# A change to a kernel

A Trainium2 kernel in raw Bass. Each change is traced through the code before it is run; then its result is given, and at the end why.

## The inputs

From the reference program:

~~~python
D_MODEL = 1024
BATCH = 1
SEQ = 512
DEPTH = 2
GRID_W = 64
CTX_LEN = 256
N_MIXERS = 2
RMS_EPS = 1e-6
RW_HEAD = 64
RW_WIDTH = D_MODEL
RW_HEADS = RW_WIDTH // RW_HEAD
W_LORA = 64
A_LORA = 64
RW_IN_COLS = 4 * RW_WIDTH + 2 * (W_LORA + A_LORA)
RW_MIX_COLS = 3 * RW_WIDTH + 2 * (W_LORA + A_LORA)
GN_EPS = 64e-5
DA_HEADS = 8
DA_HEAD = 64
DA_VHEAD = 2 * DA_HEAD
DA_QW = DA_HEADS * 2 * DA_HEAD
DA_VW = DA_HEADS * DA_VHEAD
DA_GW = DA_VW
DA_IN_COLS = 2 * DA_QW + DA_VW + DA_GW
SUBLN_EPS = 1e-5
ROPE_THETA = 10000.0
ROPE_FREQS = DA_HEAD // 4
Q_BLOCK = 128
N_A = (DEPTH + 1) // 2
N_B = DEPTH // 2
EPS = 1e-6
N_MOD = 9
GROUP_W = 256
MIX_W = 4 * GROUP_W
FNET_HEADS = 4
FNET_HD = GROUP_W // FNET_HEADS
MLA_HEADS = 4
QK_NOPE = 64
QK_ROPE = 32
AXIS_ROPE = QK_ROPE // 2
V_HD = 64
Q_RANK = 192
KV_RANK = 128
ROPE_BASE = 10000.0
SGU_HEADS = 4
SGU_HD = GROUP_W // SGU_HEADS
SGU_CHUNK = 128
POOL_WINDOWS = (2, 4, 8, 16)
POOL_GROUPS = len(POOL_WINDOWS)
D_FF = 2816
OFF_F = 0
def setup_inputs(seed=0):
    out = dict(first_inputs(seed))
    for name, value in second_inputs(seed + 1).items():
        if name != "x":
            out[name + "_2"] = value
    return out
def setup_inputs(seed=0):
    import zlib
    import numpy as np
    out = dict(_drawn_inputs(seed))
    spreads = {}
    factors = {'norm_g': 6.042,
     'rw_w2': 44.588,
     'rw_a0': 7.036,
     'rw_a2': 7.198,
     'rw_gn_g': 64.0,
     'rw_gn_b': 64.0,
     'da_qn': 42.377,
     'da_kn': 49.826,
     'da_lam': 8.0,
     'da_subln': 177.336,
     'ctx_2': 64.0,
     'c_ctx_2': 20.191,
     'g_ffn1_2': 21.368,
     'g_q_2': 200.0,
     'w_uq_2': 10.314,
     'g_kv_2': 200.0,
     'g_sgu_2': 29.208,
     'b_sgu_2': 200.0,
     's_pool_2': 22.52,
     'g_ffn2_2': 22.216,
     'rw_kk': 6.877,
     'b_ada_2': 8.0,
     'w13_ffn1_2': 4.157,
     'w2_ffn1_2': 4.194,
     'g_mix_2': 6.58,
     'w_in_2': 2.972,
     'w_fnet_2': 23.799,
     'w_ukv_2': 3.398,
     'w_sgu_2': 8.0,
     'w_pool_2': 8.0,
     'w_out_2': 2.939,
     'w13_ffn2_2': 4.161,
     'w2_ffn2_2': 4.17}
    for name, (base, spread) in spreads.items():
        noise = np.random.default_rng([zlib.crc32(name.encode()), seed]).standard_normal(out[name].shape)
        drawn = base * np.exp(spread * noise) if base else spread * noise
        out[name] = jnp.asarray(drawn.astype(out[name].dtype))
    for name, factor in factors.items():
        out[name] = (out[name] * factor).astype(out[name].dtype)
    return out
~~~

## The kernel

This version passes the check below. Parts that the changes do not touch are left out, as marked.

~~~python
import math
from contextlib import ExitStack
import concourse.bass as bass
import numpy as np
from concourse import mybir
from concourse.alu_op_type import AluOpType as ALU
F32 = mybir.dt.float32
F32R = mybir.dt.float32r
ACT = mybir.ActivationFunctionType
AX = mybir.AxisListType.X
P = 128
D = 1024
# ... lines 13 to 21 left out
D_FF = 2816
DA_HEADS = 8
FT = D_FF // P
# ... lines 25 to 104 left out
    out, at = {}, 0
# ... lines 106 to 121 left out
SIGNALS = (
# ... lines 123 to 131 left out
    "mix_table1_ready", "mix_table2_ready", "mix_table3_ready", "mix_w_ready", "mk_summed", "mla_out", "mn_done",
# ... lines 133 to 144 left out
SHARED = {
# ... lines 146 to 176 left out
    "da_hat_ready": "y_done",
    "da_normed_ready": "y2_done",
    "bonus_taken": "lam_exps",
    "pair_w_ready_r": "mix_table0_ready",
    "pair_w_ready_v": "mix_table1_ready",
    "pair_w_ready_g": "mix_table2_ready",
    "mk_copied": "lam_sums",
    "mk_masked": "lam_row",
    "rw_w_hi": "kv_copied",
    "rw_w_lo": "latents_copied",
    "rw_x_hi": "gelu_ready",
    "rw_x_lo": "pooled",
    "lora_tile_read": "gate_normed",
    "y_stashed": "mla_out",
    "y_back": "max_ready",
    "da_w_ready2": "am_done",
    "da_x_hi": "am_masked",
    "da_x_lo": "as_done",
    "da_w_hi": "as_ready",
    "da_w_lo": "block_ready",
    "da_x_lo_odd": "bonus_ready",
    "x_sums_made": "streams_ready",
    "x_sums_hi": "state_ready",
    "x_sums_lo": "scan_done",
    "w_sums_made": "t_ready",
    "products_copied": "x_ready",
    "products_added": "u_copied",
    "last_squares_added": "pads_zeroed",
    "last_tiles_done": "k_taken",
    "lora_w_hi": "q_taken",
    "lora_w_lo": "k_taken",
    "ada_w_ready2": "attn_ready",
    "ada_w_ready3": "attn_transposed",
# ... lines 210 to 215 stand in the diff
    def __init__(self, nc, stack, name):
        self.h = stack.enter_context(nc.semaphore(name))
        self.name, self.base, self.per = name, 1, 1
    def at(self, i, k):
        return self.per * i + (self.base + k)
class Chain:
    def __init__(self, eng, own, i=0, before=()):
        self.eng, self.own, self.i, self.count = eng, own, i, dict(before)
    def mark(self, ins, sig=None):
        sig = sig or self.own
        ins.then_inc(sig.h, 1)
        self.count[sig] = self.count.get(sig, 0) + 1
        return sig
    def __call__(self, ins, sig=None):
        sig = self.mark(ins, sig)
        self.eng.wait_ge(sig.h, sig.at(self.i, self.count[sig]))
    def end(self, before={}):
        for sig, n in self.count.items():
            n -= before.get(sig, 0)
            assert n == sig.per, f"{sig.name}: {n} a turn, stated {sig.per}"
class RowNorm:
    def __init__(self, K, C, at, buf, sum_banks, pair=False):
        self.K, self.C, self.at, self.buf, self.sum_banks, self.pair = K, C, at, [b[:, 0:C] for b in buf], sum_banks, pair
        self.parts = BOTH if C == T else ((0, C // 2), (C // 2, C // 2))
        self.adds = KT - 3 if pair else KT - 2
        sig = K.sig
        self.sq_ready, self.acc_ready, self.last_ready = sig("squares_ready"), sig("squares_added"), sig("last_squares_added")
        self.sum_done = sig("norm_sum_done")
        self.std_ready, self.rec_ready, self.rstd_done = sig("norm_std_ready"), sig("norm_rstd_ready"), sig("norm_rstd_broadcast")
        self.std, self.rec = K.small[:, 0:C // P], K.small[:, 8:8 + C // P]
    def tiles(self, p):
        c0, n = self.parts[p]
        return range(c0 // P, (c0 + n) // P)
# ... lines 249 to 278 left out
        at = self.sum_at(p) + t[0]
# ... lines 280 to 314 left out
class Kernel:
# ... lines 316 to 341 left out
    def mixer_buffers(self, scope, tag, wkv=False):
# ... lines 343 to 345 left out
        self.ring = self.sb(scope, f"weight_ring_{tag}", 2 * FT * 256)
# ... lines 347 to 358 left out
    def sig(self, name, per=1):
        s = self.signals[name]
        s.per = per
        return s
    def advance(self, turns, *sigs):
        for s in sigs:
            s.base += s.per * turns
# ... lines 366 to 369 left out
        at, n = self.const_at[name]
        return self.consts[:, at:at + n]
    def par(self, name):
        at, n = PARAM_AT[name]
# ... lines 374 to 377 left out
        out, at = [], 0
# ... lines 379 to 408 left out
        mm, tt = nc.tensor.matmul, nc.vector.tensor_tensor
        sig = self.sig
# ... lines 411 to 632 left out
    def linear(self, name, x, segs, gate, C_norm, norm_at, also):
        nc, PS, X = self.nc, self.PS, self.x3(self.X)
        C, G = segs[-1][0] + segs[-1][1], 4
        n_hn, n_ring, n_y = KT * T, 2 * FT * 256, KT * T
# ... lines 637 to 644 left out
        sig, mm = self.sig, nc.tensor.matmul
# ... lines 646 to 767 left out
    def ffn(self, layer, which, segs, m, gain, tag, following):
# ... lines 769 to 773 left out
        PLAIN, RING, GR = 2, 11, 6
        A11, A21, A12, A22, S1, S2, S4 = range(7)
        S3 = A21
        P1, P2, P5, P7, P6, P4, P3 = range(7)
        operand_of = (A11, A12, S1, S3, S2, A22, S4)
        bank_of = (0, 1, 2, 0, 0, 0, 2)
        units = []
        for u in range(FT):
            units.append(("g", u))
            if u % 4 == 0 and 4 <= u <= 16:
                units.append(("w", u // 4 - 1))
        units += [("w", 4), ("w", 5)]
        slots, loads, begin = [], [], {}
        for kind, u in units:
# ... lines 788 to 797 left out
        tiles_of = lambda c: range(4 * c, min(4 * c + 4, FT))
        order, held = [], []
        for kind, u in units:
# ... lines 801 to 803 left out
            elif kind == "g":
                order += [q + P1] + held + [q + P2, q + P6, q + P5, q + P7]
# ... lines 806 to 839 left out
        tt, stt, mm = nc.vector.tensor_tensor, nc.vector.scalar_tensor_tensor, nc.tensor.matmul
        bank = lambda b, n=H: PS[:, b * 512:b * 512 + n]
        spans = [(0, C)] if C <= 512 else [(0, H), (H, H)]
        sig = self.sig
# ... lines 844 to 847 left out
        whi, wlo, wsum, slot_done, out_done = sig("w_hi_ready0"), sig("w_lo_ready0"), sig("w_sums_made"), sig("tile_done0"), sig("group_out0")
        copied, u_made = sig("products_copied"), sig("products_added")
        sil_ready, g_ready, ghi, glo = sig("silu_a_ready0"), sig("g_full_ready0"), sig("g_hi_ready0"), sig("g_lo_ready")
        first_bank, at_bank = {}, 0
        for kind, u in units:
# ... lines 853 to 861 left out
        def raw(q):
# ... lines 863 to 866 left out
            b11, b12, b21, b22 = w[:, 0, 0:4], w[:, 1, 0:4], w[:, 0, 4:8], w[:, 1, 4:8]
            return (b11, b12, b21, b22)[part] if u < PLAIN else (b11, b21, b11, b12, b11, b21, b22)[part]
        with nc.Block() as block:
            @block.sync
            def _(sp):
                for n, (kind, u, j) in list(enumerate(loads))[2:]:
                    sp.wait_ge(wlo.h, wlo.at(0, last_slot[n - 2] + 1))
                    if kind == "g":
                        src = self.dram[f"w13_{which}"][layer, u // (FT // 2), u % (FT // 2)].rearrange("p k n -> p (k n)")
# ... lines 876 to 878 left out
                if following:
                    sp.wait_ge(wlo.h, wlo.at(0, Q))
# ... lines 881 to 883 left out
            def _(pe):
# ... lines 885 to 894 left out
                def plain_group(u):
# ... lines 896 to 899 left out
                    for k in range(KT):
                        if u == 0:
                            pe.wait_ge(lo_ready.h, lo_ready.at(0, k + 1))
                        if k % 4 == 0:
                            pe.wait_ge(wlo.h, wlo.at(0, q + 2 + k // 2))
# ... lines 905 to 910 left out
                def quarter(q):
                    _, u, part, _ = slots[q]
                    s, b, x = u - PLAIN, bank_no("g", u, bank_of[part]), operand_of[part]
                    first = part in (P1, P2, P5)
                    if part == P1:
                        take_bank(b, sil_ready, 2 * u + 2)
                    elif part == P2:
                        take_bank(b, u_made, 3 * s + 1)
                    elif part == P5:
                        take_bank(b, u_made, 3 * s + 3)
                    elif part == P3:
                        pe.wait_ge(u_made.h, u_made.at(0, 3 * s + 2))
                    else:
                        pe.wait_ge(copied.h, copied.at(0, 3 * s + {P6: 1, P7: 2, P4: 3}[part]))
# ... lines 925 to 928 left out
                    pe.wait_ge(wlo.h, wlo.at(0, q + 1))
# ... lines 930 to 933 left out
                def second(slot):
# ... lines 935 to 938 left out
                    pe.wait_ge(wlo.h, wlo.at(0, slot + 1))
# ... lines 940 to 977 left out
            def _(act):
                def split(q):
                    kind, u, part, n = slots[q]
                    made = {P5: 1, P7: 2, P6: 3, P4: 4}.get(part, 0) if kind == "g" and u >= PLAIN else 0
                    if made:
                        act.wait_ge(wsum.h, wsum.at(0, 4 * (u - PLAIN) + made))
# ... lines 984 to 1005 left out
                def copy_product(u, x):
                    nc.scalar.copy(x, bank(bank_no("g", u, 0))).then_inc(copied.h, 1)
                def after(n):
# ... lines 1009 to 1015 left out
                    elif strassen and part == P1:
# ... lines 1017 to 1022 left out
                    elif strassen and part == P6:
# ... lines 1024 to 1026 left out
                        act.wait_ge(u_made.h, u_made.at(0, s + 1))
# ... lines 1028 to 1071 left out
            def _(dve):
                def split(q):
# ... lines 1074 to 1077 left out
                    tt(SL[:, q % RING], raw(q), SH[:, q % RING].bitcast(F32), ALU.subtract).then_inc(wlo.h, 1)
                    if not strassen or part not in (P1, P2, P5, P7):
                        return
                    b11, b21, _, b12, _, _, b22 = [raw(begin[kind, u] + x) for x in range(7)]
                    out, x, y, made = {P1: (b11, b12, b11, 0), P2: (b12, b22, b12, 1), P5: (b11, b22, b11, 2), P7: (b21, b21, b11, 3)}[part]
                    dve.wait_ge(wlo.h, wlo.at(0, q + 1))
                    if made:
                        dve.wait_ge(wsum.h, wsum.at(0, s + made))
                    tt(out, x, y, ALU.subtract).then_inc(wsum.h, 1)
                def add_bank(u, x, b):
                    tt(x, bank(bank_no("g", u, b)), x, ALU.add).then_inc(u_made.h, 1)
# ... lines 1089 to 1117 left out
                def after(n):
# ... lines 1119 to 1134 left out
                    elif u >= PLAIN and part == P2:
                        done()
                        dve.wait_ge(copied.h, copied.at(0, s + 1))
                        add_bank(u, X1, 1)
                    elif u >= PLAIN and part == P7:
                        done()
                        dve.wait_ge(copied.h, copied.at(0, s + 3))
                        add_bank(u, X3, 2)
                    elif u >= PLAIN and part == P3:
                        done()
                        add_bank(u, X2, 2)
                        dve.wait_ge(u_made.h, u_made.at(0, s + 3))
# ... lines 1147 to 1190 left out
        norm.end()
        self.advance(1, gain_ready, half_ready)
        self.advance(KT, hat_ready, full_ready, hi_ready, lo_ready)
        self.advance(5, sums_made, sums_hi, sums_lo)
        self.advance((len(loads) + 1) // 2, w_ready[0])
        self.advance(len(loads) // 2, w_ready[1])
        self.advance(Q, whi, wlo)
        self.advance(Q - 1, slot_done)
        self.advance(1, last_done)
        self.advance(4 * (FT - PLAIN), wsum)
        self.advance(3 * (FT - PLAIN), u_made, copied)
        self.advance(2 * FT, sil_ready, g_ready)
        self.advance(FT, ghi, glo)
        self.advance(6 * KT + 1, out_done)
    def ffn_sevens(self, layer, which, m, gain, tag, following):
        nc, PS, X = self.nc, self.PS, self.x3(self.X)
        H, rstd_at = T // 2, 6 * 512
        parts = [(c, c0, n) for c, (c0, n) in enumerate(BOTH)]
        in_half = ([(0, 0, H)], [(0, H, LAT - H), (1, LAT, T - LAT)])
        shift, scale, gate = m(0), m(1), m(2)
        PLAIN, RING, RAW = 2, 8, 4
        A11, A21, A12, A22, S1, S2, S4 = range(7)
        S3 = A21
        G11, G12, G22, GS2, GS3, GS4, GS1 = range(7)
        P1, P2, P5, P7, P6, P4, P3 = range(7)
        x_operand = (A11, A12, S1, S3, S2, A22, S4)
        g_operand = (G11, G12, GS1, GS3, GS2, G22, GS4)
        bank_of = (0, 1, 2, 0, 0, 0, 2)
        target = ((0, 0), (0, 0), (1, 1), (1, 1), (1, 0), (0, 1), (1, 0))
        units = []
        for u in range(FT):
            units.append(("g", u, 0))
            if u % 4 == 0 and 4 <= u <= 16:
# ... lines 1224 to 1230 stand in the diff
            if unit not in sevens:
                slots += held + [(unit, part) for part in range(4)]
                held = []
            elif kind == "g":
                slots += [(unit, P1)] + held[0:1] + [(unit, P5)] + held[1:2] + [(unit, P6), (unit, P2), (unit, P7)]
                held = [(unit, P4), (unit, P3)]
            else:
                slots += [(unit, P1)] + held[0:1] + [(unit, P2)] + held[1:2] + [(unit, P5), (unit, P6), (unit, P3), (unit, P7)]
                held = [(unit, P4)]
        Q = len(slots)
        slot_of = {x: q for q, x in enumerate(slots)}
        last_slot = [max(q for q in range(Q) if slots[q][0] == unit) for unit in units]
        used_up = lambda q: (slot_of[slots[q][0], 3] if slots[q][0][0] == "g" and slots[q][0][1] < PLAIN else q) + 1
        splits_at, nxt = [], RING
        for n in range(Q):
            splits_at.append([])
            while nxt < Q and used_up(nxt - RING) <= n + 1 and len(splits_at[n]) < 2:
                splits_at[n].append(nxt)
                nxt += 1
            assert n + 1 == Q or n + 1 < nxt
        product_no, out_no, copy_no = {}, {}, {}
        for q, (unit, part) in enumerate(slots):
            if unit in sevens and unit[0] == "w":
                product_no[q] = len(product_no) + 1
                for ab in range(2):
                    if part == P1:
                        copy_no[q, ab] = len(copy_no) + 1
                    else:
                        out_no[q, ab] = len(out_no) + 1
            elif unit in sevens and part in (P1, P6, P7):
                copy_no[q, 0] = len(copy_no) + 1
        outs = len(out_no)
        pair_end = {slot_of[("g", u, 0), 3 if u < PLAIN else P3]: u for u in range(1, FT, 2)}
        AHt, ALt, OHt, OLt, SHt, SLt, temps, early = self.place(tag, [
            ("x_hi", 7 * 4 * H, F32R), ("x_lo", 7 * 4 * H, F32R), ("g_hi", 7 * 2 * H, F32R), ("g_lo", 7 * 2 * H, F32R),
            ("w_hi", RING * 512, F32R), ("w_lo", RING * 512, F32R), ("ffn_tiles", 2 * H + RAW * T, F32),
            ("x_full", 12 * T, F32, 2 * 7 * 4 * H)])
        AH, AL = (t.rearrange("p (o k n) -> p o k n", o=7, k=4) for t in (AHt, ALt))
        OH, OL = (t.rearrange("p (o k n) -> p o k n", o=7, k=2) for t in (OHt, OLt))
        GH, GL = (t[:, 0:2 * T].rearrange("p (s n) -> p s n", n=T) for t in (AHt, ALt))
        SH, SL = (t.rearrange("p (s k n) -> p s k n", k=4, n=P) for t in (SHt, SLt))
        land = self.land
        X2, X3 = (temps[:, H * n:H * n + H] for n in range(2))
        first_sums = temps[:, 2 * H + 2 * T:5 * H + 2 * T].rearrange("p (o n) -> p o n", o=3)
        SG = [temps[:, 2 * H + T * n:2 * H + T * n + T] for n in range(RAW)]
        raw_pair = lambda u: temps[:, 2 * H + T * ((u - 1) % RAW):2 * H + T * ((u - 1) % RAW) + 2 * T].rearrange("p (o n) -> p o n", n=H)
        F = [early[:, T * a:T * a + T] for a in (2, 3, 4, 5, 8, 9, 10, 11)]
        F4 = early[:, 2 * T:6 * T].rearrange("p (k n) -> p k n", n=T)
        halves = lambda t: t.rearrange("p (h n) -> p h n", h=2)
        pair_of = lambda t, k: t[:, 2 * (k // 4):2 * (k // 4) + 2, k % 4]
        A = self.small[:, 48:64].rearrange("p (k c) -> p k c", c=2)
        half = self.small[:, 32:48].rearrange("p (k c) -> p k c", c=2)
        tt, stt, mm = nc.vector.tensor_tensor, nc.vector.scalar_tensor_tensor, nc.tensor.matmul
        bank = lambda b, n=H: PS[:, b * 512:b * 512 + n]
        sig = self.sig
        gain_ready, half_ready, own = sig("norm_gain_ready"), sig("half_gate_ready"), sig("dve_order")
        hat_ready, full_ready, hi_ready, lo_ready = sig("normed_ready"), sig("norm_out_ready"), sig("x_hi_ready"), sig("x_lo_ready")
# ... lines 1288 to 1294 stand in the diff
            b = min((n, b) for b, n in enumerate(released) if n < at)[1]
            banks[key], freed[key] = b, release[b]
            released[b], release[b] = until, (sig_, count)
        for q, (unit, part) in enumerate(slots):
            kind, u, _ = unit
            if unit in sevens and part in (P1, P5):
                for x, last in ((0, P4), (1, P2)) if part == P1 else ((2, P3),):
                    for ab in range(2 if kind == "w" else 1):
                        end = slot_of[unit, last]
                        s = u - PLAIN
                        use = (out_done, out_no[end, ab]) if kind == "w" else ((sil_ready, 2 * u + 2), (sil_ready, 2 * u + 1), (u_made, 2 * s + 2))[x]
                        allot((unit, x, ab), q, end, *use)
            elif kind == "g" and part == 0 and unit not in sevens:
                for x in range(4):
                    allot((unit, x), q, q + 3, *((sil_ready, 2 * u + x + 1) if x < 2 else (g_ready, 2 * u + x - 1)))
            elif (kind, u, part) == ("w", 5, 0):
                last_bank = min((max(released[b:b + 2]), b) for b in (0, 2, 4, 6))[1]
        bank_at = lambda unit, part, ab=0: banks[unit, bank_of[part], ab]
        plain_bank = lambda u, n: banks[("g", u, 0), n]
        out_bank = lambda n: (last_bank + 2 * n) % 8
        idle = 4 if out_bank(4) != 6 else 5
        norm = RowNorm(self, T, rstd_at, [early[:, T * a:T * a + T] for a in (0, 1, 4)], (out_bank(idle), out_bank(idle) + 1), pair=True)
        last_done = sig("last_tiles_done", 3)
        def quarters(unit):
            w = land[loads[unit] % 2]
            if unit[0] == "w":
                w = w.rearrange("p (s k n) -> p s k n", s=4, n=P)
                return [w[:, s] for s in range(4)]
            w = w.rearrange("p (k j n) -> p j k n", j=2, n=P)
            return w[:, 0, 0:4], w[:, 1, 0:4], w[:, 0, 4:8], w[:, 1, 4:8]
        def raw(q):
            unit, part = slots[q]
            b11, b12, b21, b22 = quarters(unit)
            return ((b11, b21, b11, b12, b11, b21, b22) if unit in sevens else (b11, b12, b21, b22))[part]
        with nc.Block() as block:
            @block.sync
            def _(sp):
                for n, (kind, u, j) in list(enumerate(units))[2:]:
                    sp.wait_ge(wlo.h, wlo.at(0, last_slot[n - 2] + 1))
                    if kind == "g":
                        src = self.dram[f"w13_{which}"][layer, u // (FT // 2), u % (FT // 2)].rearrange("p k n -> p (k n)")
# ... lines 1336 to 1338 left out
                if following:
                    sp.wait_ge(wlo.h, wlo.at(0, Q))
# ... lines 1341 to 1343 left out
            def _(pe):
# ... lines 1345 to 1352 left out
                def plain_group(u):
# ... lines 1354 to 1357 left out
                    for k in range(KT):
                        if u == 0:
                            pe.wait_ge(lo_ready.h, lo_ready.at(0, k + 1))
                        if k % 4 == 0:
                            pe.wait_ge(wlo.h, wlo.at(0, q + 2 + k // 2))
# ... lines 1363 to 1368 left out
                def quarter(q):
                    unit, part = slots[q]
                    s, b, x, r = unit[1] - PLAIN, bank_at(unit, part), x_operand[part], q % RING
                    first = part in (P1, P5)
                    if first:
                        free_bank((unit, bank_of[part], 0))
                    elif part == P3:
                        pe.wait_ge(u_made.h, u_made.at(0, 2 * s + 1))
                    else:
                        pe.wait_ge(copied.h, copied.at(0, copy_no[slot_of[unit, {P2: P1, P6: P1, P7: P6, P4: P7}[part]], 0]))
                    if s == 0 and part == P5:
# ... lines 1380 to 1382 left out
                    pe.wait_ge(wlo.h, wlo.at(0, q + 1))
# ... lines 1384 to 1386 left out
                def second(q):
                    unit, part = slots[q]
                    first, x, r = part in (P1, P5), g_operand[part], q % RING
                    pe.wait_ge(glo.h, glo.at(0, 4 * unit[1] + (3 if part in (P1, P2, P4) else 4)))
                    pe.wait_ge(wlo.h, wlo.at(0, q + 1))
                    for ab in range(2):
# ... lines 1393 to 1395 left out
                        elif part in (P2, P6):
                            pe.wait_ge(copied.h, copied.at(0, copy_no[slot_of[unit, P1], ab]))
                        else:
                            pe.wait_ge(out_done.h, out_done.at(0, out_no[slot_of[unit, {P3: P5, P7: P6, P4: P7}[part]], ab]))
                        for k in range(2):
                            ins = triple(bank(b), SH[:, r, 2 * ab + k], SL[:, r, 2 * ab + k], OH[:, x, k], OL[:, x, k], k == 0 and first, k == 1, not first)
                        ins.then_inc((first_done if ab == 0 else slot_done).h, 1)
                def last_two(q):
                    part, r = slots[q][1], q % RING
                    if part == 0:
                        pe.wait_ge(glo.h, glo.at(0, FT))
                    pe.wait_ge(wlo.h, wlo.at(0, q + 1))
                    for n in (2 * part, 2 * part + 1):
                        for p, c0, cn in parts:
                            if n < 4 and release[out_bank(n) + p]:
                                pe.wait_ge(release[out_bank(n) + p][0].h, release[out_bank(n) + p][0].at(0, release[out_bank(n) + p][1]))
                            elif n >= 4:
                                pe.wait_ge(out_done.h, out_done.at(0, outs + n - 3))
                            for k in range(2):
                                at = 2 * (n % 2) + k
                                ins = triple(bank(out_bank(n) + p, cn), SH[:, r, at], SL[:, r, at], GH[:, k, c0:c0 + cn], GL[:, k, c0:c0 + cn], k == 0, k == 1)
                            if n == KT - 1 or (n, p) == (KT - 2, 1):
                                ins.then_inc(last_done.h, 1)
                    if part < 3:
                        ins.then_inc(slot_done.h, 1)
                self.keep_awake(0, 7)
                for q, ((kind, u, _), part) in enumerate(slots):
                    if (kind, u) == ("w", 5):
                        last_two(q)
                    elif kind == "w":
                        second(q)
                    elif u >= PLAIN:
                        quarter(q)
                    elif part == 0:
                        plain_group(u)
                norm.spread(pe, (out_done.h, out_done.at(0, outs + idle + 1)), 1)
# ... lines 1432 to 1448 stand in the diff
                def split(q):
                    unit, part = slots[q]
# ... lines 1451 to 1457 stand in the diff
                        act.wait_ge(slot_done.h, slot_done.at(0, used_up(q - RING)))
                    nc.scalar.copy(SH[:, q % RING], raw(q)).then_inc(whi.h, 1)
                def gate_half(u, h, src):
                    if u >= RAW:
                        act.wait_ge(glo.h, glo.at(0, 2 * (u // 2) - 2))
                    elif u >= PLAIN:
                        act.wait_ge(sums_lo.h, sums_lo.at(0, 4))
                    nc.scalar.activation(SG[u % RAW][:, h * H:h * H + H], src, ACT.Silu).then_inc(sil_ready.h, 1)
                def g_high(u):
                    act.wait_ge(g_ready.h, g_ready.at(0, 2 * u + 2))
                    g = raw_pair(u)
                    if u == FT - 1:
                        act.wait_ge(slot_done.h, slot_done.at(0, slot_of[("g", u, 0), P3] + 1))
                        for s in range(2):
                            nc.scalar.copy(GH[:, s], SG[(u - 1 + s) % RAW]).then_inc(ghi.h, 1)
                        return
                    if u == 1:
                        act.wait_ge(sums_lo.h, sums_lo.at(0, 5))
                    if u >= 4:
                        act.wait_ge(slot_done.h, slot_done.at(0, slot_of[("w", u // 4 - 1, 1), P4] + 1))
                    k = u % 4 // 2
                    nc.scalar.copy(OH[:, G11, k], g[:, 0])
                    nc.scalar.copy(OH[:, G12:G22 + 1, k], g[:, 2:4]).then_inc(ghi.h, 1)
                def g_sums_high(u):
                    act.wait_ge(g_sums.h, g_sums.at(0, u // 2 + 1))
                    nc.scalar.copy(OH[:, GS2:GS1 + 1, u % 4 // 2], raw_pair(u)).then_inc(ghi.h, 1)
                def x_sums(at):
                    act.wait_ge(sums_made.h, sums_made.at(0, at + 1))
                    if at < 4:
                        nc.scalar.copy(AH[:, S1:S4 + 1, at], first_sums).then_inc(sums_hi.h, 1)
                    else:
                        act.wait_ge(slot_done.h, slot_done.at(0, slot_of[("g", PLAIN - 1, 0), 3] + 1))
                        nc.scalar.copy(AH[:, S3], F4[:, :, 0:H]).then_inc(sums_hi.h, 1)
                def copy_product(q, x, ab=0):
                    nc.scalar.copy(x, bank(bank_at(*slots[q], ab))).then_inc(copied.h, 1)
                def copy_first(q, ab=0):
# ... lines 1494 to 1497 left out
                    copy_product(q, bank(bank_at(unit, P2, ab)), ab)
                def after(n):
# ... lines 1500 to 1505 left out
                    elif unit in sevens and kind == "w" and part == P1:
                        act.wait_ge(first_done.h, first_done.at(0, product_no[n]))
# ... lines 1508 to 1510 left out
                    elif unit in sevens and kind == "g" and part == P1:
                        done()
                        copy_first(n)
                    elif unit in sevens and kind == "g" and part == P6:
# ... lines 1515 to 1517 left out
                    elif unit in sevens and kind == "g" and part == P2:
                        done()
                        gate_half(u, 0, bank(bank_at(unit, P2)))
                    elif unit in sevens and kind == "g" and part == P7:
# ... lines 1522 to 1524 left out
                    elif unit in sevens and kind == "g" and part == P4:
# ... lines 1526 to 1529 left out
                    if pair_end.get(n - 4, FT) < FT - 1:
                        g_sums_high(pair_end[n - 4])
                    if n == slot_of[("g", PLAIN - 1, 0), 3]:
                        x_sums(4)
                    for q in splits_at[n]:
                        split(q)
                    if (kind, u) == ("w", 5):
                        if part == 3:
                            norm.root_table(act)
                        for k in (2 * part, 2 * part + 1)[0:1 if part == 3 else 2]:
                            act.wait_ge(out_done.h, out_done.at(0, outs + k + 1))
                            norm.square(act, k)
                split(0)
                split(1)
                for k in range(KT):
                    act.wait_ge(hat_ready.h, hat_ready.at(0, k + 1))
                    for c, c0, n in parts:
                        f = F[k][:, c0:c0 + n]
                        ins = nc.scalar.activation(f, f, ACT.Identity, bias=shift[:, k, c:c + 1])
                    ins.then_inc(full_ready.h, 1)
                    act.wait_ge(full_ready.h, full_ready.at(0, k + 1))
                    nc.scalar.copy(pair_of(AH, k), halves(F[k])).then_inc(hi_ready.h, 1)
                    if k >= 2:
                        split(k)
                for at in range(4):
                    x_sums(at)
                for n in range(Q):
                    after(n)
                for p in range(2):
                    act.wait_ge(out_done.h, out_done.at(0, outs + KT + p))
                    norm.square_last(act, p)
                for p in range(2):
                    norm.root(act, p)
            @block.vector
            def _(dve):
# ... lines 1565 to 1570 stand in the diff
                    g = SG[u % RAW][:, h * H:h * H + H]
                    dve.wait_ge(sil_ready.h, sil_ready.at(0, 2 * u + h + 1))
                    tt(g, g, value, ALU.mult).then_inc(g_ready.h, 1)
                def g_low(u):
                    g, k = raw_pair(u), u % 4 // 2
                    if u == FT - 1:
                        for s in range(2):
                            dve.wait_ge(ghi.h, ghi.at(0, u + s))
                            tt(GL[:, s], SG[(u - 1 + s) % RAW], GH[:, s].bitcast(F32), ALU.subtract).then_inc(glo.h, 1)
                        return
                    dve.wait_ge(ghi.h, ghi.at(0, u))
                    tt(OL[:, G11, k], g[:, 0], OH[:, G11, k].bitcast(F32), ALU.subtract)
                    tt(OL[:, G12:G22 + 1, k], g[:, 2:4], OH[:, G12:G22 + 1, k].bitcast(F32), ALU.subtract).then_inc(glo.h, 1)
                def g_sum(u):
                    g = raw_pair(u)
                    dve.wait_ge(glo.h, glo.at(0, u))
                    L(tt(g[:, 3], g[:, 1], g[:, 3], ALU.add))
                    L(tt(g[:, 1], g[:, 0], g[:, 1], ALU.subtract))
                    L(tt(g[:, 0], g[:, 3], g[:, 0], ALU.subtract))
                    tt(g[:, 2], g[:, 2], g[:, 0], ALU.subtract).then_inc(g_sums.h, 1)
                def g_sums_low(u):
                    k = u % 4 // 2
                    dve.wait_ge(ghi.h, ghi.at(0, u + 1))
                    tt(OL[:, GS2:GS1 + 1, k], raw_pair(u), OH[:, GS2:GS1 + 1, k].bitcast(F32), ALU.subtract).then_inc(glo.h, 1)
                def add_out(q, ab):
                    unit, part = slots[q]
                    x, h = target[part]
                    x, at = x + 4 * unit[2] + 2 * ab, 512 * bank_at(unit, part, ab) - h * H
                    if part in (P7, P3):
                        dve.wait_ge(out_done.h, out_done.at(0, out_no[slot_of[unit, P5 if part == P7 else P6], ab]))
                    for c, c0, cn in in_half[h]:
                        xs = X[:, x, c0:c0 + cn]
                        ins = stt(xs, PS[:, at + c0:at + c0 + cn], half[:, x, c:c + 1], xs, ALU.mult, ALU.add)
# ... lines 1604 to 1618 left out
                def after(n):
# ... lines 1620 to 1637 left out
                    elif kind == "w" and part != P1:
                        dve.wait_ge(first_done.h, first_done.at(0, product_no[n]))
# ... lines 1640 to 1645 left out
                    elif unit in sevens and kind == "g" and part == P7:
                        done()
                        dve.wait_ge(copied.h, copied.at(0, copy_no[n, 0]))
                        add_bank(unit, X3)
                    elif unit in sevens and kind == "g" and part == P3:
                        done()
                        add_bank(unit, X2)
                        dve.wait_ge(u_made.h, u_made.at(0, s + 2))
# ... lines 1654 to 1657 left out
                    if pair_end.get(n - 3, FT) < FT - 1:
                        g_sum(pair_end[n - 3])
                    if pair_end.get(n - 5, FT) < FT - 1:
# ... lines 1661 to 1671 left out
                        ins = stt(F[k][:, c0:c0 + n], X[:, k, c0:c0 + n], A[:, k, c:c + 1], PS[:, rstd_at + c0:rstd_at + c0 + n], ALU.mult, ALU.mult)
                    ins.then_inc(hat_ready.h, 1)
                dve.wait_ge(gain_ready.h, gain_ready.at(0, 1))
                hat(0)
                split(0)
                split(1)
                hat(1)
                for k in range(KT):
                    if 0 < k < KT - 1:
                        hat(k + 1)
                    dve.wait_ge(hi_ready.h, hi_ready.at(0, k + 1))
                    tt(pair_of(AL, k), halves(F[k]), pair_of(AH, k).bitcast(F32), ALU.subtract).then_inc(lo_ready.h, 1)
                    if k >= 2:
                        split(k)
                dve.wait_ge(half_ready.h, half_ready.at(0, 1))
                for at in range(4):
                    x_sum(at)
                    if at == 3:
                        L.mark(tt(F4[:, :, 0:H], F4[:, :, 0:H], F4[:, :, H:T], ALU.subtract), sums_made)
                    x_sum_low(at)
                for n in range(Q):
                    after(n)
                for p in range(2):
                    norm.add_last(dve, p)
                for p in range(2):
                    norm.reciprocal(dve, L, p)
                self.advance(L.count[own], own)
        norm.end()
        self.advance(1, gain_ready, half_ready)
        self.advance(KT, hat_ready, full_ready, hi_ready, lo_ready)
        self.advance(5, sums_made, sums_hi, sums_lo)
        self.advance((len(units) + 1) // 2, w_ready[0])
        self.advance(len(units) // 2, w_ready[1])
# ... lines 1705 to 1711 stand in the diff
        self.advance(FT, ghi, glo)
        self.advance(FT // 2 - 1, g_sums)
        self.advance(len(product_no), first_done)
        self.advance(outs + KT + 1, out_done)
    def final(self, gain):
        nc, PS, X = self.nc, self.PS, self.x3(self.X)
        made, stored = self.sig("normed_ready"), self.sig("stored", 16)
        out, = self.place("end", [("last_normed", KT * LAT, F32)])
        out = out.rearrange("p (k n) -> p k n", n=LAT)
        with nc.Block() as block:
            @block.vector
            def _(dve):
                for k in range(KT):
                    nc.vector.scalar_tensor_tensor(out[:, k], X[:, k, 0:LAT], gain[:, k:k + 1], PS[:, 6 * 512:7 * 512], ALU.mult, ALU.mult).then_inc(made.h, 1)
            @block.sync
            def _(sp):
                for k in range(KT):
                    sp.wait_ge(made.h, made.at(0, k + 1))
                    sp.dma_start(self.dram["out"][:, k], out[:, k]).then_inc(stored.h, 16)
                sp.wait_ge(stored.h, stored.at(KT - 1, 16))
        self.advance(KT, made, stored)
    def shift(self, L, U, tmp, out, mu):
        nc = self.nc
        L(nc.vector.tensor_tensor(tmp[:, 0:770], U[:, 0:770], U[:, 2:772], ALU.add))
        L(nc.vector.scalar_tensor_tensor(tmp[:, 0:770], tmp[:, 0:770], 0.5, U[:, 1:771], ALU.mult, ALU.subtract))
        L(nc.vector.scalar_tensor_tensor(out[:, 0:LAT], tmp[:, 0:LAT], mu, U[:, 1:1 + LAT], ALU.mult, ALU.add))
        L(nc.vector.scalar_tensor_tensor(out[:, LAT:T], tmp[:, LAT + 2:T + 2], mu, U[:, LAT + 3:T + 3], ALU.mult, ALU.add))
    def rwkv_split(self):
        y, land = KT * T + 2 * FT * 256, 44672
        some, more, lo, h0, h1, wlo = self.overlay("rwkv", [
            ("rw_x_hi", 6 * T, y), ("rw_x_hi2", 2 * T, land), ("rw_x_lo", KT * T, 0), ("rw_w_hi0", KT * P, land + 2 * T),
            ("rw_w_hi1", KT * P, land + 2 * T + KT * P), ("rw_w_lo", 4096, KT * T)])
        hi = [(some if k < 6 else more)[:, T * (k % 6):T * (k % 6) + T] for k in range(KT)]
        return hi, self.x3(lo), [h.rearrange("p (k n) -> p k n", n=P) for h in (h0, h1)], wlo.rearrange("p (k n) -> p k n", n=512)
# ... lines 1746 to 1748 left out
    def rwkv(self):
# ... lines 1750 to 1798 left out
        sig = self.sig
# ... lines 1800 to 1811 left out
        t_done, t_ready = sig("t_done", 10), sig("t_ready", 10)
# ... lines 1813 to 1816 left out
        mn_done, block_ready = sig("mn_done", 8), sig("block_ready", 2)
# ... lines 1818 to 1842 left out
        mm, tt, stt = nc.tensor.matmul, nc.vector.tensor_tensor, nc.vector.scalar_tensor_tensor
# ... lines 1844 to 1848 left out
        with nc.Block() as block:
# ... lines 1850 to 1908 left out
            def _(pe):
# ... lines 1910 to 2102 left out
                def transitions(i, e):
                    for n, (b, d) in enumerate(bds):
# ... lines 2105 to 2110 left out
                        for c, h in tiles:
                            ins = mm(bank(4 * e + 2 + c)[half(h), n * CH:n * CH + CH], kbb[e][half(c), b, 2 + d, h],
                                     GK[e][half(c), b, d, h, 0], start=False, stop=True)
                            if n == 5:
                                ins.then_inc(mn_done.h, 1)
# ... lines 2116 to 2355 left out
            def _(dve):
# ... lines 2357 to 2483 left out
                def blocks_of(i, L):
# ... lines 2485 to 2508 left out
                    for e in range(2):
                        dve.wait_ge(mn_done.h, mn_done.at(i, 4 * e + 4))
# ... lines 2511 to 2553 left out
        self.advance(PAIRS, w_hi, w_lo, *w_ready, lw_ready, proj_done, u_copied, gate_ready, lora_done, rates_ready, fac_ready, ls_ready,
# ... lines 2555 to 2557 left out
                     y2_ready, mn_done, block_ready, o_done, o_copied, rt_ready, mk_summed, scan_done, state_ready, oscan_done, o_ready,
# ... lines 2559 to 2571 left out
        part = lambda t: (t[:, 0:LAT], t[:, LAT:QK_N])
# ... lines 2573 to 2605 left out
        mm, tt, stt = nc.tensor.matmul, nc.vector.tensor_tensor, nc.vector.scalar_tensor_tensor
        sig = self.sig
# ... lines 2608 to 2641 left out
        at, n_rope = self.phase_at["rope_da"]
# ... lines 2643 to 3204 left out
        total, slots, at, done, due = sum(p[2] for p in parts), [], 0, 0.0, 0.0
# ... lines 3206 to 3228 left out
        slots = self.land
# ... lines 3230 to 3267 left out
        mm, tt, stt = nc.tensor.matmul, nc.vector.tensor_tensor, nc.vector.scalar_tensor_tensor
# ... lines 3269 to 3284 left out
        sig = self.sig
# ... lines 3286 to 3846 left out
def packed(i):
# ... lines 3848 to 3867 left out
    for n in (1, 2):
        w13 = a[f"w13_ffn{n}_2"].reshape(DEPTH, KT, P, 2, FT, P)
        out[f"w13_{n}"] = np.ascontiguousarray(w13.transpose(0, 4, 2, 1, 3, 5)).reshape(DEPTH, 2, FT // 2, P, KT, 2 * P)
        w2 = a[f"w2_ffn{n}_2"].reshape(DEPTH, FT, P, KT, P)
# ... lines 3872 to 3929 left out
~~~

## The check

Each version is built for the chip and then run in the instruction-level simulator with its race detector on. The run must end, and the outputs must be finite and agree with the reference within bounds. A version can fail by a data race, a semaphore race, a deadlock, NaN or inf, wrong values, a read of memory that it has not written, or a refusal by the build. The simulator fills memory that was never written with NaN and refuses most reads of bytes that still belong to an earlier tile.

## Change 1, to the kernel above

~~~diff
--- before.py
+++ after.py
@@ -210,6 +210,7 @@
     "ada_w_rest": "probs_ready",
     "k_rstd_wide": "heads_copied",
     "first_product_done": "tr_done",
+    "w2_sums_made": "mn_done",
     "g_sums_made": "xz_done",
 }
 class Signal:
@@ -1224,7 +1225,7 @@
                 units += [("w", u // 4 - 1, 0), ("w", u // 4 - 1, 1)]
         units += [("w", 4, 0), ("w", 4, 1), ("w", 5, 0)]
         loads = {unit: n for n, unit in enumerate(units)}
-        sevens = {unit: n for n, unit in enumerate(x for x in units if (x[1] >= PLAIN if x[0] == "g" else x[1] < 5))}
+        sevens = {unit: unit[1] - PLAIN if unit[0] == "g" else 2 * unit[1] + unit[2] for unit in units if (unit[1] >= PLAIN if unit[0] == "g" else unit[1] < 5)}
         slots, held = [], []
         for unit in units:
             kind, u, _ = unit
@@ -1288,7 +1289,7 @@
         sums_made, sums_hi, sums_lo = sig("x_sums_made"), sig("x_sums_hi"), sig("x_sums_lo")
         w_ready = [sig(f"w_ready{s}", 16) for s in range(2)]
         whi, wlo, wsum, slot_done, out_done = sig("w_hi_ready0"), sig("w_lo_ready0"), sig("w_sums_made"), sig("tile_done0"), sig("group_out0")
-        copied, u_made, first_done = sig("products_copied"), sig("products_added"), sig("first_product_done")
+        copied, u_made, first_done, wsum2 = sig("products_copied"), sig("products_added"), sig("first_product_done"), sig("w2_sums_made")
         sil_ready, g_ready, ghi, glo, g_sums = sig("silu_a_ready0"), sig("g_full_ready0"), sig("g_hi_ready0"), sig("g_lo_ready"), sig("g_sums_made")
         banks, released, release, freed = {}, [-1] * 8, [None] * 8, {}
         def allot(key, at, until, sig_, count):
@@ -1432,17 +1433,19 @@
             @block.gpsimd
             def _(pool):
                 for unit, s in sevens.items():
+                    if unit[0] == "g":
+                        continue
                     b11, b12, b21, b22 = quarters(unit)
                     pool.wait_ge(wlo.h, wlo.at(0, slot_of[unit, P1] + 1))
-                    nc.gpsimd.tensor_tensor(b11, b12, b11, ALU.subtract).then_inc(wsum.h, 1)
-                    pool.wait_ge(wsum.h, wsum.at(0, 4 * s + 1))
-                    nc.gpsimd.tensor_tensor(b12, b22, b12, ALU.subtract).then_inc(wsum.h, 1)
+                    nc.gpsimd.tensor_tensor(b11, b12, b11, ALU.subtract).then_inc(wsum2.h, 1)
+                    pool.wait_ge(wsum2.h, wsum2.at(0, 4 * s + 1))
+                    nc.gpsimd.tensor_tensor(b12, b22, b12, ALU.subtract).then_inc(wsum2.h, 1)
                     pool.wait_ge(wlo.h, wlo.at(0, slot_of[unit, P5] + 1))
-                    pool.wait_ge(wsum.h, wsum.at(0, 4 * s + 2))
-                    nc.gpsimd.tensor_tensor(b11, b22, b11, ALU.subtract).then_inc(wsum.h, 1)
+                    pool.wait_ge(wsum2.h, wsum2.at(0, 4 * s + 2))
+                    nc.gpsimd.tensor_tensor(b11, b22, b11, ALU.subtract).then_inc(wsum2.h, 1)
                     pool.wait_ge(wlo.h, wlo.at(0, max(slot_of[unit, P2], slot_of[unit, P5]) + 1))
-                    pool.wait_ge(wsum.h, wsum.at(0, 4 * s + 3))
-                    nc.gpsimd.tensor_tensor(b21, b21, b11, ALU.subtract).then_inc(wsum.h, 1)
+                    pool.wait_ge(wsum2.h, wsum2.at(0, 4 * s + 3))
+                    nc.gpsimd.tensor_tensor(b21, b21, b11, ALU.subtract).then_inc(wsum2.h, 1)
                 norm.add_first(pool)
             @block.scalar
             def _(act):
@@ -1451,7 +1454,8 @@
                     n = loads[unit]
                     made = {P5: 1, P7: 2, P6: 3, P4: 4}.get(part, 0) if unit in sevens else 0
                     if made:
-                        act.wait_ge(wsum.h, wsum.at(0, 4 * sevens[unit] + made))
+                        sums = wsum if unit[0] == "g" else wsum2
+                        act.wait_ge(sums.h, sums.at(0, 4 * sevens[unit] + made))
                     else:
                         act.wait_ge(w_ready[n % 2].h, w_ready[n % 2].at(n // 2, 16))
                     if q >= RING:
@@ -1565,6 +1569,22 @@
                 def split(q):
                     dve.wait_ge(whi.h, whi.at(0, q + 1))
                     tt(SL[:, q % RING], raw(q), SH[:, q % RING].bitcast(F32), ALU.subtract).then_inc(wlo.h, 1)
+                    unit, part = slots[q]
+                    if unit[0] == "w" or unit not in sevens or part not in (P1, P5, P2):
+                        return
+                    b11, b12, b21, b22 = quarters(unit)
+                    made = lambda n: dve.wait_ge(wsum.h, wsum.at(0, 4 * sevens[unit] + n))
+                    dve.wait_ge(wlo.h, wlo.at(0, q + 1))
+                    if part == P1:
+                        tt(b11, b12, b11, ALU.subtract).then_inc(wsum.h, 1)
+                        made(1)
+                        tt(b12, b22, b12, ALU.subtract).then_inc(wsum.h, 1)
+                    elif part == P5:
+                        made(2)
+                        tt(b11, b22, b11, ALU.subtract).then_inc(wsum.h, 1)
+                    else:
+                        made(3)
+                        tt(b21, b21, b11, ALU.subtract).then_inc(wsum.h, 1)
                 def add_bank(unit, x):
                     tt(x, bank(bank_at(unit, P5)), x, ALU.add).then_inc(u_made.h, 1)
                 def gated(u, h, value):
@@ -1705,7 +1725,8 @@
         self.advance(Q, whi, wlo)
         self.advance(Q - 1, slot_done)
         self.advance(1, last_done)
-        self.advance(4 * len(sevens), wsum)
+        self.advance(4 * (FT - PLAIN), wsum)
+        self.advance(40, wsum2)
         self.advance(2 * (FT - PLAIN), u_made)
         self.advance(len(copy_no), copied)
         self.advance(2 * FT, sil_ready, g_ready)
~~~

### Trace

1. Hunks in order.
 - `SHARED` gains `"w2_sums_made": "mn_done"`.
 - `sevens` turns from one running count into two: `unit[1] - PLAIN` for "g" units and `2 * unit[1] + unit[2]` for "w" units.
 - The signal `wsum2` is taken.
 - The gpsimd loop skips "g" units and counts its four subtractions on `wsum2`.
 - Scalar `split` picks `wsum` or `wsum2`.
 - Vector `split` makes the four subtractions of a "g" unit in the `land` quarters.
 - The advances become `4 * (FT - PLAIN)` for `wsum` and 40 for `wsum2`.

2. Numbering. FT = 2816/128 = 22 and PLAIN = 2, so the "g" keys run u = 2..21 and give 0..19, or 80 increments. `4 * (FT - PLAIN)` is 80. The "w" units below 5 are u = 0..3, added at g 4, 8, 12 and 16, then u = 4, each with j = 0, 1. The index 2u + j gives 0..9, ascending in the order of `units`. Four each makes 40, which is the constant written. The filter is unchanged, so `unit in sevens` has the same members. The printed users of the value are the gpsimd loop and the `split` functions. `quarters` uses `loads`, and `quarter` uses `unit[1] - PLAIN`. Consistent.

3. Is the shared handle safe? `mn_done` belongs to rwkv, taken as `sig("mn_done", 8)`, with increments from the tensor engine and a closing advance over PAIRS turns. Here `sig("w2_sums_made")` sets `per` to 1, and `at(0, k)` is base + k. If the alias is the same `Signal`, as the other entries such as `"w_sums_made": "t_ready"` imply, the base moves by 40 after 40 increments, and a call of rwkv sets `per` to 8 itself. The two uses sit in different `nc.Block()`s. The alias code and lines 146 to 176 are left out, so whether another signal of this phase also maps to `mn_done` cannot be read. None of the printed entries does.

4. Which quarters are read when? For a seven, `raw` gives P1 b11, P2 b21, P5 b11, P7 b12, P6 b11, P4 b21, P3 b22. The "g" slot order is P1, held, P5, held, P6, P2, P7, with P4 and P3 falling into the next unit.

5. First trip, unit ("g", 2, 0), s = 0. Slots 0..7 are the plain units 0 and 1. P1 is slot 8, P5 slot 9, P6 10, P2 11, P7 12 (held is empty here). On vector, `split(8)` waits `whi` 9, so the scalar copy of b11 is complete. It subtracts, then waits its own `wlo` 9, so its own read of b11 has finished. Then b11 = b12 − b11 makes `wsum` 1, `made(1)` waits for it, and b12 = b22 − b12 makes 2. The second subtraction overwrites b12, which the first one read, and the wait orders that.

6. `split(9)`, P5: the scalar engine waits `wsum` 1 before copying b11. Vector waits `whi` 10, subtracts, waits `wlo` 10 and `made(2)`, then writes b11 = b22 − b11 for 3. Both readers of the former b11 are complete: scalar by `whi`, vector by `wlo`.

7. `split(10)`, P6: scalar waits for 3 and copies the new b11. Vector follows `whi` 11, so its read of b11 is ordered after the write through the scalar engine. `split(11)`, P2: both engines read the original b21; then `wlo` 12 and `made(3)`, and b21 = b21 − b11 makes 4. The fourth only reads b11, so P6's readers are not disturbed. P7 waits for 2 and reads b12. P4 waits for 4 and reads b21. P3 reads b22, which nothing overwrites.

8. Are the values the same? The removed gpsimd lines computed b12 − b11, b22 − b12, b22 − b11, b21 − b11 in this order, and the "g" path has the same operands in the same order. Nothing changes numerically.

9. A middle trip with interleaving: ("g", 5, 0) follows w(0,1), whose held P4 goes between P1 and P5. In vector `split` the "w" slot returns before any subtraction, and the P1, P5, P2 order within the "g" unit stays. P2 of unit u precedes P1 of unit u + 1, so `wsum` counts 4s + 1..4s + 4 in order. All increments come from vector, so no wait on it can be met by another engine's increment.

10. The "w" units on gpsimd: `wlo` waits at `slot_of[unit, P1]`, P5 and max(P2, P5) are kept, and each subtraction after a unit's first waits the previous one on `wsum2`. With s = 9 the last wait is 39 and the last increment 40. Scalar waits `sums.at(0, 4 * sevens[unit] + made)` on the matching counter. Only gpsimd increments it.

11. Can the DMA overwrite a tile still in use? The sync queue waits `wlo.at(0, last_slot[n - 2] + 1)`. For "g", P3 is last and P4's split precedes it. P4's scalar copy waits for the fourth sum, so `wlo` at P3 implies all four are complete. For "w", P4 is last and waits for the fourth on `wsum2`. First reads of b12, b21 and b22 by vector follow `whi` of P1, whose scalar copy waited `w_ready` for the whole tile, since P1 has made = 0. So no unwritten bytes are read.

12. Deadlock? The new vector waits are only on `wlo` and `wsum`, both incremented by earlier vector instructions. Scalar waits for P5, P6, P7, P4 need sums issued inside vector `split` of P1, P5, P1, P2, all earlier slots. Before, gpsimd waited for `wlo` of those same splits before making these sums, so the scalar-to-vector dependency reaches no later than it did. The eight start-up splits are plain slots and return early. The last unit, ("g", 21, 0), ends at 4·19 + 4 = 80, and nothing waits beyond it. Some of `after` is left out, but its printed split order is by `splits_at`.

13. Legality: the new operands are the F32 SBUF quarters of `land`, at most two tensor inputs, all at partition 0, so the two-quadrant hazard the Trainium skill describes on its Vector engine page does not arise. That page also warns that same-engine read-after-write needs a semaphore: `made` supplies one between the subtractions, and the reads of the sums in vector `split` follow `whi`, whose scalar copy waited on `wsum`.

14. Forecast: no fault is found in the printed lines. The riskiest access is the vector overwrite of b21 after P2, closed by `dve.wait_ge(wlo.h, wlo.at(0, q + 1))` with the earlier `whi` wait. What remains open is the unseen part of `SHARED`. A pass is expected.

Verdict before the run: it passes the check (chance of passing: 93 in 100).

### Result

The version passed the check. It also gave the right result on a Trainium2 chip.

## Why change 1 passed

A near version failed with a semaphore race:

~~~text
SemaphoreRace: DVE (I-27958) increments semaphore 231:t_ready from 101 to 102 and is not ordered after Activation (I-26753)'s wait for it >= 101, which can be met by Pool (I-26407) (incremented it to 101) and also by this update: on hardware the wait may pass after either.
~~~

From that version to this one:

~~~diff
--- before.py
+++ after.py
@@ -211,4 +211,5 @@
     "k_rstd_wide": "heads_copied",
     "first_product_done": "tr_done",
+    "w2_sums_made": "mn_done",
     "g_sums_made": "xz_done",
 }
@@ -1225,5 +1226,5 @@
         units += [("w", 4, 0), ("w", 4, 1), ("w", 5, 0)]
         loads = {unit: n for n, unit in enumerate(units)}
-        sevens = {unit: n for n, unit in enumerate(x for x in units if (x[1] >= PLAIN if x[0] == "g" else x[1] < 5))}
+        sevens = {unit: unit[1] - PLAIN if unit[0] == "g" else 2 * unit[1] + unit[2] for unit in units if (unit[1] >= PLAIN if unit[0] == "g" else unit[1] < 5)}
         slots, held = [], []
         for unit in units:
@@ -1289,5 +1290,5 @@
         w_ready = [sig(f"w_ready{s}", 16) for s in range(2)]
         whi, wlo, wsum, slot_done, out_done = sig("w_hi_ready0"), sig("w_lo_ready0"), sig("w_sums_made"), sig("tile_done0"), sig("group_out0")
-        copied, u_made, first_done = sig("products_copied"), sig("products_added"), sig("first_product_done")
+        copied, u_made, first_done, wsum2 = sig("products_copied"), sig("products_added"), sig("first_product_done"), sig("w2_sums_made")
         sil_ready, g_ready, ghi, glo, g_sums = sig("silu_a_ready0"), sig("g_full_ready0"), sig("g_hi_ready0"), sig("g_lo_ready"), sig("g_sums_made")
         banks, released, release, freed = {}, [-1] * 8, [None] * 8, {}
@@ -1437,13 +1438,13 @@
                     b11, b12, b21, b22 = quarters(unit)
                     pool.wait_ge(wlo.h, wlo.at(0, slot_of[unit, P1] + 1))
-                    nc.gpsimd.tensor_tensor(b11, b12, b11, ALU.subtract).then_inc(wsum.h, 1)
-                    pool.wait_ge(wsum.h, wsum.at(0, 4 * s + 1))
-                    nc.gpsimd.tensor_tensor(b12, b22, b12, ALU.subtract).then_inc(wsum.h, 1)
+                    nc.gpsimd.tensor_tensor(b11, b12, b11, ALU.subtract).then_inc(wsum2.h, 1)
+                    pool.wait_ge(wsum2.h, wsum2.at(0, 4 * s + 1))
+                    nc.gpsimd.tensor_tensor(b12, b22, b12, ALU.subtract).then_inc(wsum2.h, 1)
                     pool.wait_ge(wlo.h, wlo.at(0, slot_of[unit, P5] + 1))
-                    pool.wait_ge(wsum.h, wsum.at(0, 4 * s + 2))
-                    nc.gpsimd.tensor_tensor(b11, b22, b11, ALU.subtract).then_inc(wsum.h, 1)
+                    pool.wait_ge(wsum2.h, wsum2.at(0, 4 * s + 2))
+                    nc.gpsimd.tensor_tensor(b11, b22, b11, ALU.subtract).then_inc(wsum2.h, 1)
                     pool.wait_ge(wlo.h, wlo.at(0, max(slot_of[unit, P2], slot_of[unit, P5]) + 1))
-                    pool.wait_ge(wsum.h, wsum.at(0, 4 * s + 3))
-                    nc.gpsimd.tensor_tensor(b21, b21, b11, ALU.subtract).then_inc(wsum.h, 1)
+                    pool.wait_ge(wsum2.h, wsum2.at(0, 4 * s + 3))
+                    nc.gpsimd.tensor_tensor(b21, b21, b11, ALU.subtract).then_inc(wsum2.h, 1)
                 norm.add_first(pool)
             @block.scalar
@@ -1454,5 +1455,6 @@
                     made = {P5: 1, P7: 2, P6: 3, P4: 4}.get(part, 0) if unit in sevens else 0
                     if made:
-                        act.wait_ge(wsum.h, wsum.at(0, 4 * sevens[unit] + made))
+                        sums = wsum if unit[0] == "g" else wsum2
+                        act.wait_ge(sums.h, sums.at(0, 4 * sevens[unit] + made))
                     else:
                         act.wait_ge(w_ready[n % 2].h, w_ready[n % 2].at(n // 2, 16))
@@ -1724,5 +1726,6 @@
         self.advance(Q - 1, slot_done)
         self.advance(1, last_done)
-        self.advance(4 * len(sevens), wsum)
+        self.advance(4 * (FT - PLAIN), wsum)
+        self.advance(40, wsum2)
         self.advance(2 * (FT - PLAIN), u_made)
         self.advance(len(copy_no), copied)
~~~

The change moves the four weight subtractions of each "g" seven from gpsimd to vector and leaves those of the "w" sevens on gpsimd. It could most easily have broken in the count. With one `wsum`, vector and gpsimd both increment a semaphore on which scalar `split` waits, and neither queue orders the other's increments.

The near version did that. Its message names `t_ready`, to which `SHARED` maps `"w_sums_made"`: an Activation wait for 101 could be met by a Pool increment to 101 and also by a DVE increment from 101 to 102. The exact unit is likely a "w" seven beside a "g" seven; the message does not name it.

Here `sums = wsum if unit[0] == "g" else wsum2` gives each engine its own counter. Vector alone raises `wsum`, 4·20 = 80 times. Gpsimd alone raises `wsum2`, 4·10 = 40 times. `sevens` now numbers each kind from 0, so `4 * sevens[unit] + made` names one increment of one engine. The rule, that a wait must not be meetable by different unordered increments, comes from the message.

Within vector, `dve.wait_ge(wlo.h, wlo.at(0, q + 1))` and `made(n)` order each overwrite after the earlier read or write. In the kernel before the change gpsimd alone raised `wsum` in this block, which protected the single counter there.

The trace in hindsight. The forecast was right. Steps 9 and 10 decided it: `wsum` is raised by vector alone and `wsum2` by gpsimd alone, the property the near version lacked. Step 2 recounts correctly: 20 "g" sevens make 80, 10 "w" sevens make 40.

Step 11 is right in "For "w", P4 is last": for `("w", k, 0)` the next unit is `("w", k, 1)`, whose slots take `held`, so P4 is still the last slot.

Step 3 rested on left-out lines (the alias code and part of `SHARED`), and step 12 partly on the unseen part of `after`. The result settles both for the simulator: sharing `mn_done` raised no semaphore race and nothing deadlocked. The chip gave the right result in its own run.

To carry over. When part of a series of counted increments moves to another engine while the rest stays, check that each semaphore waited on by exact count is still raised by one engine, or that every increment a wait does not count is ordered after the wait or after the increments it counts, and that the numbering behind each count restarts per semaphore.
